# A change to a kernel

A Trainium2 kernel in Tile for eight cores. Each change is traced through the code before it is run; then its result is given, and at the end why.

## The reference

~~~python
import jax, jax.numpy as jnp
from jax import lax
import numpy as np
D_MODEL = 1024
BATCH = 1
SEQ = 1024
DEPTH = 1
D_MIX = D_MODEL
D_CONV = D_MIX // 2
D_RET = D_MIX - D_CONV
N_RET_HEADS = 4
RET_HEAD_DIM = D_RET // N_RET_HEADS
CONV_WIDTH = 31
CHUNK = 128
D_FF = ((8 * D_MODEL // 3 + 255) // 256) * 256
D_PLE = 256
ROPE_BASE = 10000.0
EPS = 1e-6
D_IN = 2 * D_CONV + 4 * D_RET
kernel_name = "hymba_conformer_retention_block"
def rmsnorm(x, w):
    xf = x.astype(jnp.float32)
    y = xf * lax.rsqrt(jnp.mean(xf * xf, axis=-1, keepdims=True) + EPS)
    return (y * w.astype(jnp.float32)).astype(x.dtype)
def layernorm(x, w, b):
    xf = x.astype(jnp.float32)
    mu = jnp.mean(xf, axis=-1, keepdims=True)
    var = jnp.mean(jnp.square(xf - mu), axis=-1, keepdims=True)
    y = (xf - mu) * lax.rsqrt(var + EPS)
    return (y * w.astype(jnp.float32) + b.astype(jnp.float32)).astype(x.dtype)
def rotary(t, pos):
    half = t.shape[-1] // 2
    freqs = ROPE_BASE ** (-jnp.arange(half, dtype=jnp.float32) / half)
    ang = pos[:, None] * freqs[None, :]
    cos = jnp.cos(ang)[None, :, None, :]
    sin = jnp.sin(ang)[None, :, None, :]
    t1, t2 = t[..., :half], t[..., half:]
    return jnp.concatenate([t1 * cos - t2 * sin, t1 * sin + t2 * cos], axis=-1)
def conformer_conv(u_a, u_b, dw_w, dw_b, ln_w, ln_b):
    u = u_a * jax.nn.sigmoid(u_b)
    y = lax.conv_general_dilated(
        u, dw_w[:, None, :].astype(u.dtype), window_strides=(1,),
        padding=[(CONV_WIDTH - 1, 0)],
        dimension_numbers=("NWC", "WIO", "NWC"),
        feature_group_count=D_CONV)
    y = y + dw_b
    y = layernorm(y, ln_w, ln_b)
    return jax.nn.silu(y)
def chunkwise_retention(q, k, v):
    b, s, h, dh = q.shape
    nc = s // CHUNK
    log_g = jnp.log(1.0 - 2.0 ** (-5.0 - jnp.arange(h, dtype=jnp.float32)))
    idx = jnp.arange(CHUNK, dtype=jnp.float32)
    rel = idx[:, None] - idx[None, :]
    decay_in = jnp.where(rel >= 0, jnp.exp(log_g[:, None, None] * jnp.maximum(rel, 0.0)), 0.0)
    q_decay = jnp.exp(log_g[:, None] * (idx + 1.0))[None, :, :, None]
    k_decay = jnp.exp(log_g[:, None] * (CHUNK - 1.0 - idx))[None, :, :, None]
    chunk_decay = jnp.exp(log_g * CHUNK)[None, :, None, None]
    def to_chunks(t):
        return t.reshape(b, nc, CHUNK, h, dh).transpose(1, 0, 3, 2, 4)
    def step(state, qkv):
        qc, kc, vc = qkv
        scores = jnp.einsum("bhid,bhjd->bhij", qc, kc) * decay_in[None]
        inner = jnp.einsum("bhij,bhjd->bhid", scores, vc)
        cross = jnp.einsum("bhid,bhde->bhie", qc, state) * q_decay
        new_state = state * chunk_decay + jnp.einsum("bhjd,bhje->bhde", kc * k_decay, vc)
        return new_state, inner + cross
    state0 = jnp.zeros((b, h, dh, dh), jnp.float32)
    _, out = lax.scan(step, state0, (to_chunks(q), to_chunks(k), to_chunks(v)))
    return out.transpose(1, 0, 3, 2, 4).reshape(b, s, h, dh)
def retention_group(hq, hk, hv, hg):
    b, s, _ = hq.shape
    shp = (b, s, N_RET_HEADS, RET_HEAD_DIM)
    pos = jnp.arange(s, dtype=jnp.float32)
    q = rotary(hq.reshape(shp).astype(jnp.float32), pos)
    k = rotary(hk.reshape(shp).astype(jnp.float32), pos) * (RET_HEAD_DIM ** -0.5)
    v = hv.reshape(shp).astype(jnp.float32)
    o = chunkwise_retention(q, k, v)
    o = o * lax.rsqrt(jnp.mean(o * o, axis=-1, keepdims=True) + EPS)
    o = o.reshape(b, s, D_RET).astype(hg.dtype)
    return jax.nn.silu(hg) * o
def setup_float32(seed: int = 0) -> dict:
    key = jax.random.key(0)
    ks = jax.random.split(key, 20)
    f32 = jnp.float32
    def nrm(k, shape, scale):
        return jax.random.normal(k, shape, f32) * scale
    def gain(k, shape):
        return 1.0 + 0.01 * jax.random.normal(k, shape, f32)
    L = DEPTH
    return {
        "x": nrm(ks[0], (BATCH, SEQ, D_MODEL), 1.0),
        "p": nrm(ks[1], (DEPTH, BATCH, SEQ, D_PLE), 1.0),
        "mix_pre_norm": gain(ks[2], (L, D_MODEL)),
        "w_in": nrm(ks[3], (L, D_MODEL, D_IN), D_MODEL ** -0.5),
        "conv_dw_w": nrm(ks[4], (L, CONV_WIDTH, D_CONV), CONV_WIDTH ** -0.5),
        "conv_dw_b": nrm(ks[5], (L, D_CONV), 0.01),
        "conv_ln_w": gain(ks[6], (L, D_CONV)),
        "conv_ln_b": nrm(ks[7], (L, D_CONV), 0.01),
        "w_out": nrm(ks[8], (L, D_MIX, D_MODEL), D_MIX ** -0.5),
        "mix_post_norm": gain(ks[9], (L, D_MODEL)),
        "ffn_pre_norm": gain(ks[10], (L, D_MODEL)),
        "w_ffn_gate": nrm(ks[11], (L, D_MODEL, D_FF), D_MODEL ** -0.5),
        "w_ffn_up": nrm(ks[12], (L, D_MODEL, D_FF), D_MODEL ** -0.5),
        "w_ffn_down": nrm(ks[13], (L, D_FF, D_MODEL), D_FF ** -0.5),
        "ffn_post_norm": gain(ks[14], (L, D_MODEL)),
        "w_ple_gate": nrm(ks[15], (L, D_MODEL, D_MODEL), D_MODEL ** -0.5),
        "w_ple_proj": nrm(ks[16], (L, D_PLE, D_MODEL), D_PLE ** -0.5),
        "ple_post_norm": gain(ks[17], (L, D_MODEL)),
    }
def reference_float32(x, p, mix_pre_norm, w_in, conv_dw_w, conv_dw_b, conv_ln_w, conv_ln_b,
              w_out, mix_post_norm, ffn_pre_norm, w_ffn_gate, w_ffn_up, w_ffn_down,
              ffn_post_norm, w_ple_gate, w_ple_proj, ple_post_norm):
    for i in range(DEPTH):
        h = rmsnorm(x, mix_pre_norm[i])
        u = h @ w_in[i]
        c0, c1 = D_CONV, 2 * D_CONV
        u_a, u_b = u[..., :c0], u[..., c0:c1]
        hq = u[..., c1:c1 + D_RET]
        hk = u[..., c1 + D_RET:c1 + 2 * D_RET]
        hv = u[..., c1 + 2 * D_RET:c1 + 3 * D_RET]
        hg = u[..., c1 + 3 * D_RET:]
        y_conv = conformer_conv(u_a, u_b, conv_dw_w[i], conv_dw_b[i], conv_ln_w[i], conv_ln_b[i])
        y_ret = retention_group(hq, hk, hv, hg)
        y = jnp.concatenate([y_conv, y_ret], axis=-1) @ w_out[i]
        x = x + rmsnorm(y, mix_post_norm[i])
        h = rmsnorm(x, ffn_pre_norm[i])
        f = (jax.nn.silu(h @ w_ffn_gate[i]) * (h @ w_ffn_up[i])) @ w_ffn_down[i]
        x = x + rmsnorm(f, ffn_post_norm[i])
        e = jax.nn.sigmoid(x @ w_ple_gate[i]) * (p[i].astype(x.dtype) @ w_ple_proj[i])
        x = x + rmsnorm(e, ple_post_norm[i])
    return x
_drawn_inputs = setup_float32
def setup_float32(seed=0):
    import zlib
    import numpy as np
    out = dict(_drawn_inputs(seed))
    spreads = {}
    factors = {'mix_pre_norm': 12.188,
     'conv_dw_b': 15.701,
     'conv_ln_w': 36.962,
     'conv_ln_b': 38.432,
     'mix_post_norm': 32.619,
     'ffn_pre_norm': 39.768,
     'ffn_post_norm': 175.449,
     'ple_post_norm': 200.0}
    for name, (base, spread) in spreads.items():
        noise = np.random.default_rng([zlib.crc32(name.encode()), seed]).standard_normal(out[name].shape)
        drawn = base * np.exp(spread * noise) if base else spread * noise
        out[name] = __import__('jax').numpy.asarray(drawn.astype(out[name].dtype))
    for name, factor in factors.items():
        out[name] = (out[name] * factor).astype(out[name].dtype)
    return out
def setup_inputs():
    return {k: jnp.asarray(v).astype(jnp.bfloat16) for k, v in setup_float32(0).items()}
def reference(**inputs):
    out = reference_float32(**{k: v.astype(jnp.float32) for k, v in inputs.items()})
    return jax.tree.map(lambda v: v.astype(jnp.bfloat16), out)
~~~

## The kernel

This version passes the check below.

~~~python
import contextlib
import numpy as np
import ml_dtypes
from concourse import bass, mybir
from concourse.replica_groups import get_cc_xor_peer_info
F32 = mybir.dt.float32
BF16 = mybir.dt.bfloat16
F16 = mybir.dt.float16
ACT = mybir.ActivationFunctionType
OP = mybir.AluOpType
EPS = 1e-6
GROUPS = [list(range(8))]
def input_shard_spec():
    heads = ("core_a", "core_b")
    return {"conv_dw_w": (None, None, heads), "conv_dw_b": (None, heads)}
def _tables():
    half = 64
    pos = np.arange(1024, dtype=np.float32)
    freqs = (10000.0 ** (-np.arange(half, dtype=np.float32) / half)).astype(np.float32)
    ang = pos[:, None] * freqs[None, :]
    cs = np.concatenate([np.cos(ang), np.sin(ang)], axis=1).astype(np.float32)
    cs = cs.reshape(2, 4, 128, 128).transpose(0, 2, 1, 3).astype(np.float16)
    tbl = np.zeros((8, 128, 10), np.float32)
    i = np.arange(512, dtype=np.float64).reshape(4, 128).T
    for core in range(8):
        h, hf = core // 2, core % 2
        g = 1.0 - 2.0 ** (-5.0 - h)
        tbl[core, :, 0:4] = g ** (-(i + 1.0)) * 128.0 ** -0.5
        tbl[core, :, 4:8] = EPS * g ** (-2.0 * (i + 1.0))
        tbl[core, :, 8] = hf * g ** 512.0
        tbl[core, :, 9] = hf
    ident = np.eye(128, dtype=np.float32)
    mask = np.triu(np.ones((128, 128), np.float32))
    return cs, tbl, ident, mask
def kernel(tc, ins, outs):
    nc = tc.nc
    cs_np, tbl_np, ident_np, mask_np = _tables()
    cs_d = nc.inline_tensor(cs_np, name="cs_tab")
    tbl_d = nc.inline_tensor(tbl_np, name="core_tab")
    im_d = nc.inline_tensor(np.concatenate(
        [ident_np.astype(ml_dtypes.bfloat16), mask_np.astype(ml_dtypes.bfloat16),
         ident_np.astype(np.float16).view(ml_dtypes.bfloat16)], axis=1), name="im_tab")
    pid = nc.sync.partition_id()
    half = nc.sync.snap(pid % 2)
    head = nc.sync.snap(pid // 2)
    gpid = nc.gpsimd.partition_id()
    gslot = nc.gpsimd.snap((gpid // 2) * 2)
    with tc.sbuf_pool(name="persist", bufs=1) as P, tc.sbuf_pool(name="stat", bufs=4) as ST, \
            tc.psum_pool(name="ps", bufs=2) as PS, tc.psum_pool(name="pacc", bufs=1) as PA:
        _body(tc, nc, ins, outs[0], P, ST, PS, PA, cs_d, tbl_d, im_d, pid, half, head, gslot)
def _body(tc, nc, ins, out, P, ST, PS, PA, cs_d, tbl_d, im_d, pid, half, head, gslot):
    ENG = mybir.EngineType
    sync_dep = mybir.DependencyInfo(mybir.DependencyClass.Sync, mybir.DependencyReason.DATA)
    t = {}
    t["stream"] = []
    def wload(o, i):
        stream = t["stream"]
        d = nc.sync.dma_start(out=o, in_=i)
        if len(stream) >= 4:
            tc.add_manual_dep(d.ins, stream[-4].ins.name, sync_dep, reason="bounded prefetch")
        stream.append(d)
    order = {ENG.PE, ENG.Activation, ENG.DVE, ENG.Pool}
    with tc.manual_schedule(engines=order):
        _phases(tc, nc, ins, P, ST, PS, PA, cs_d, tbl_d, im_d, pid, half, head, gslot, wload, t)
    allx, x4 = t["allx"], t["x4"]
    sets = [range(1, 3), range(4, 7), range(3, 8, 4)]
    kind = {r: i for i, q in enumerate(sets) for r in q}
    with tc.collective(replica_groups=GROUPS, shared_outs=[a[:] for a in allx], sems=6) as cc:
        for arm in tc.SwitchCoreId([ENG.Pool, ENG.SP, ENG.Activation]):
            rank = arm.logical % 8
            peer = get_cc_xor_peer_info(arm.logical, rank, node_id_4=arm.node_id_4)
            if rank != 0:
                for n in range(2):
                    cc.remote_dma(allx[n][:, rank, :], x4[n][:], remote_sem=cc.sems[3 * n + kind[rank]],
                                  pid=peer.peer_pid, routing_id=peer.peer_routing_id, dma_engine_mask=peer.peer_dma_mask)
            else:
                cc.wait_entry_barrier(synchronizes=[])
                masks = [get_cc_xor_peer_info(arm.logical + r, r, node_id_4=arm.node_id_4).peer_dma_mask for r in range(8)]
                count = [bin(q).count("1") for q in masks]
                for n in range(2):
                    for f, ranks in enumerate(sets):
                        cc.wait_inc(cc.sems[3 * n + f], sum(count[r] for r in ranks),
                                    acquire=[allx[n][:, ranks.start:ranks.stop:ranks.step, :]])
                out_v = out[0].rearrange("(p r) d -> p r d", r=8)
                pieces = [(None, n) for n in range(2)] + [(q, n) for n in range(2) for q in sets]
                for i, (q, n) in enumerate(pieces):
                    q = q or range(0, 1)
                    src = x4[n][:].unsqueeze(1) if q[0] == 0 else allx[n][:, q.start:q.stop:q.step, :]
                    eng = nc.sync if i % 2 == 0 else nc.scalar
                    eng.dma_start(out=out_v[:, q.start:q.stop:q.step, 512 * n:512 * n + 512], in_=src)
    t["pools"].close()
def _phases(tc, nc, ins, P, ST, PS, PA, cs_d, tbl_d, im_d, pid, half, head, gslot, wload, t):
    x, p = ins["x"], ins["p"]
    ds = bass.ds
    mm = nc.tensor.matmul
    V, A, G, T = nc.vector, nc.scalar, nc.gpsimd, nc.tensor
    im = P.tile([128, 384], BF16, name="im")
    ident = im[:, 0:128]
    mask = im[:, 128:256]
    ident16 = im[:, 256:384].bitcast(F16)
    tbl = P.tile([128, 10], F32, name="tbl")
    vecs_r = P.tile([64, 128], BF16, name="vecs_r")
    vecs = P.tile([128, 64], F32, name="vecs")
    expo = P.tile([128, 8], F32, name="expo")
    warm = P.tile([128, 1], F32, name="warm")
    wz = P.tile([128, 512], BF16, name="wz")
    ones_r = P.tile([1, 128], BF16, name="ones_r")
    bcr = P.tile([3, 1024], BF16, name="bcr")
    bc = P.tile([128, 3, 1024], BF16, name="bc")
    w_out = [P.tile([128, 8, 512], BF16, name=f"w_out{n}") for n in range(2)]
    w_g = P.tile([128, 8, 2816], BF16, name="w_g")
    w_u = P.tile([128, 8, 2816], BF16, name="w_u")
    w_pp = P.tile([128, 2, 1024], BF16, name="w_pp")
    xo = P.tile([128, 1024], BF16, name="xo")
    po = P.tile([128, 256], BF16, name="po")
    rc = [P.tile([128, 8, 32], F16, name=f"rc{i}") for i in range(2)]
    rr = P.tile([128, 8, 64], F16, name="rr")
    s_in = P.tile([128, 128], BF16, name="s_in")
    pproj = P.tile([128, 1024], F32, name="pproj")
    yT = P.tile([128, 4, 128], F16, name="yT")
    pT2 = P.tile([128, 2, 128], BF16, name="pT2")
    identf = P.tile([128, 128], F32, name="identf")
    ones_f = P.tile([128, 128], F32, name="ones_f")
    pj = [PA.tile([128, 512], F32, name=f"acc{n}") for n in range(2)]
    def keep_warm(n, ps):
        for _ in range(n):
            mm(ps[:], lhsT=wz[:, 0:128], rhs=wz[:], start=True, stop=True)
    def hs(n):
        return slice(512 * n, 512 * n + 512)
    def bcast_mm(i, n, tag):
        ps = PS.tile([128, 512], F32, name=tag)
        mm(ps[:], lhsT=ident[0:i + 1, i:i + 1].broadcast_to([i + 1, 128]), rhs=bcr[0:i + 1, hs(n)], start=True, stop=True)
        return ps
    def bcast(i, n, tag):
        ps = bcast_mm(i, n, tag)
        A.copy(bc[:, i, hs(n)], ps[:])
    with tc.sbuf_pool(name="ph1", bufs=1) as Q, tc.sbuf_pool(name="ph1r", bufs=2) as QR, \
            tc.collective(replica_groups=GROUPS, shared_outs=[rc[0][:], rc[1][:], s_in[:], rr[:], w_out[0][:], w_out[1][:]], sems=6) as cc:
        xs = Q.tile([128, 4, 1024], BF16, name="xs")
        xh = Q.tile([32, 1024], BF16, name="xh")
        w_in = Q.tile([128, 8, 6, 128], BF16, name="w_in")
        cs16 = Q.tile([128, 4, 128], F16, name="cs16")
        cs = Q.tile([128, 4, 128], F32, name="cs")
        G.memset(expo[:], -0.5)
        wpp_v = ins["w_ple_proj"][0].rearrange("(k p) c -> p k c", p=128)
        A.dma_start(out=im[:], in_=im_d[:, :])
        A.dma_start(out=w_pp[:, 0, :], in_=wpp_v[:, 0, :])
        A.dma_start(out=vecs_r[0:8, :], in_=ins["mix_pre_norm"][0, :].rearrange("(k p) -> k p", p=128))
        A.dma_start(out=vecs_r[25:56, :], in_=ins["conv_dw_w"][0, :, :])
        A.dma_start(out=vecs_r[24:25, :], in_=ins["conv_dw_b"][:, :])
        G.dma_start(out=vecs_r[8:16, :], in_=ins["ffn_pre_norm"][0, :].rearrange("(k p) -> k p", p=128))
        G.dma_start(out=vecs_r[16:20, :], in_=ins["conv_ln_w"][0, :].rearrange("(k p) -> k p", p=128))
        G.dma_start(out=vecs_r[20:24, :], in_=ins["conv_ln_b"][0, :].rearrange("(k p) -> k p", p=128))
        G.dma_start(out=bcr[0:1, :], in_=ins["mix_post_norm"][0:1, :])
        for c in range(4):
            nc.sync.dma_start(out=xs[:, c, :], in_=x[0, ds(half * 512 + c * 128, 128), :])
        w_in_v = ins["w_in"][0].rearrange("(k p) (s c) -> p k s c", p=128, c=512)
        SLOT = {"b": 0, "a": 1, "k": 2, "v": 3, "q": 4, "g": 5}
        for nm, s in (("b", 1), ("a", 0), ("k", 3), ("v", 4), ("q", 2), ("g", 5)):
            nc.sync.dma_start(out=w_in[:, :, SLOT[nm], :], in_=w_in_v[:, :, s, ds(head * 128, 128)])
            if nm == "b":
                nc.sync.dma_start(out=xh[:], in_=x[0, ds(half * 480, 32), :])
            if nm == "a":
                nc.sync.dma_start(out=tbl[:], in_=tbl_d[ds(pid, 1), :, :].rearrange("o p c -> (o p) c"))
            if nm == "v":
                nc.sync.dma_start(out=cs16[:], in_=cs_d[ds(half, 1), :, :, :].rearrange("o p c f -> (o p) c f"))
        nc.sync.dma_start(out=po[:], in_=p[0, 0].rearrange("(q r) d -> q r d", r=8)[:, ds(pid, 1), :].rearrange("q o d -> q (o d)"))
        nc.sync.dma_start(out=xo[:], in_=x[0].rearrange("(q r) d -> q r d", r=8)[:, ds(pid, 1), :].rearrange("q o d -> q (o d)"))
        wo_v = ins["w_out"][0].rearrange("(k p) c -> p k c", p=128)
        wload(w_pp[:, 1, :], wpp_v[:, 1, :])
        for n in range(2):
            wload(w_out[n][:, ds(half * 4, 4), :], wo_v[:, ds(half * 4, 4), hs(n)])
        wg_v = ins["w_ffn_gate"][0].rearrange("(k p) c -> p k c", p=128)
        wu_v = ins["w_ffn_up"][0].rearrange("(k p) c -> p k c", p=128)
        for j in range(0, 2816, 512):
            e = min(j + 512, 2816)
            kn = 1024 // (e - j)
            for w, v in ((w_g, wg_v), (w_u, wu_v)):
                for k in range(0, 8, kn):
                    wload(w[:, k:k + kn, j:e], v[:, k:k + kn, j:e])
        V.memset(wz[:], 0.0)
        A.activation(warm[:], expo[:, 0:1], ACT.Silu)
        G.memset(ones_r[:], 1.0)
        G.memset(ones_f[:], 1.0)
        sst = Q.tile([128, 5], F32, name="sst")
        rs = Q.tile([128, 5], F32, name="rs")
        G.memset(sst[:], 1.0)
        on16 = Q.tile([128, 128], F16, name="on16")
        onesb = Q.tile([128, 128], BF16, name="onesb")
        epst = Q.tile([64, 1], F32, name="epst")
        G.memset(on16[:], 1.0 / 512)
        G.memset(onesb[:], 1.0)
        G.memset(epst[:], EPS)
        G.tensor_copy(identf[:], ident)
        for i, nm in enumerate(("ffn_post_norm", "ple_post_norm")):
            G.dma_start(out=bcr[i + 1:i + 2, :], in_=ins[nm][0:1, :])
        keep_warm(7, pj[0])
        xT = Q.tile([128, 8, 544], BF16, name="xT")
        w16 = w_in[:].rearrange("p k s c -> p (k s c)").bitcast(F16).rearrange("p (k s c) -> p k s c", s=6, c=128)
        vb = Q.tile([128, 8], BF16, name="vb")
        rsb = Q.tile([128, 2, 4], BF16, name="rsb")
        dgr = Q.tile([128, 2, 4, 128], BF16, name="dgr")
        dgh = Q.tile([32, 32], F32, name="dgh")
        v05 = Q.tile([128, 31], F32, name="v05")
        def transp_in(src, n, off):
            tp = PS.tile([128, 8, 128], BF16, name="tp")
            for k in range(8):
                T.transpose(tp[:, k, 0:n], src[:, k * 128:(k + 1) * 128], ident[0:n, 0:n])
            V.tensor_copy(xT[:, :, off:off + n], tp[:, :, 0:n])
        def sumsq(c, src, n):
            junk = QR.tile([128, 1024], BF16, name="junk1")
            A.activation(junk[0:n, :], src, ACT.Square, scale=1.0 / 32, accum_out=sst[0:n, c:c + 1])
        def rs_pow(lo, hi):
            G.tensor_scalar(rs[:, lo:hi], sst[:, lo:hi], EPS, None, op0=OP.add)
            G.tensor_tensor(rs[:, lo:hi], rs[:, lo:hi], expo[:, lo:hi], op=OP.pow)
        def scale_w(nm, k0, k1):
            V.tensor_tensor(w16[:, k0:k1, SLOT[nm], :], w_in[:, k0:k1, SLOT[nm], :],
                            vb[:, k0:k1].unsqueeze(2).broadcast_to([128, k1 - k0, 128]), op=OP.mult)
        def scale_w_act(nm, lo, hi):
            for k in range(lo, hi):
                A.activation(w16[:, k, SLOT[nm], :], w_in[:, k, SLOT[nm], :], ACT.Copy, scale=vecs[:, k:k + 1])
        def scale_w_pool(nm, lo, hi):
            for k in range(lo, hi):
                G.tensor_scalar(w16[:, k, SLOT[nm], :], w_in[:, k, SLOT[nm], :], vecs[:, k:k + 1], 1.0, op0=OP.mult, op1=OP.mult)
        transp_in(xs[:, 0, :], 128, 32)
        sumsq(0, xs[:, 0, :], 128)
        transp_in(xs[:, 1, :], 128, 160)
        sumsq(1, xs[:, 1, :], 128)
        transp_in(xs[:, 2, :], 128, 288)
        sumsq(2, xs[:, 2, :], 128)
        vps = PS.tile([128, 64], BF16, name="B")
        T.transpose(vps[:, 0:56], vecs_r[0:56, :], ident[0:56, 0:56])
        V.tensor_copy(vb[:], vps[:, 0:8])
        V.tensor_copy(vecs[:, 0:56], vps[:, 0:56])
        V.tensor_scalar(v05[:], vps[:, 25:56], 0.5, None, op0=OP.mult)
        transp_in(xs[:, 3, :], 128, 416)
        sumsq(3, xs[:, 3, :], 128)
        NP = 24
        diag = Q.tile([128, NP, 128], BF16, name="diag")
        def diags(lo, hi):
            for j in range(lo, hi):
                G.tensor_scalar(diag[:, j, :], ident, vecs[:, 25 + j:26 + j], 0.5, op0=OP.mult, op1=OP.mult)
        diags(0, 3)
        scale_w("b", 0, 2)
        scale_w_act("b", 4, 8)
        scale_w("b", 2, 4)
        transp_in(xh[:], 32, 0)
        rs_pow(0, 4)
        diags(3, 4)
        scale_w("a", 0, 4)
        scale_w("a", 4, 8)
        sumsq(4, xh[:], 32)
        rs_pow(4, 5)
        V.tensor_copy(rsb[:, 0, :], rs[:, 0:4])
        V.tensor_tensor(rsb[:, 1, :], rs[:, 0:4], rsb[:, 0, :], op=OP.subtract)
        for i in range(2):
            V.tensor_tensor(dgr[:, i, :, :], ident.unsqueeze(1).broadcast_to([128, 4, 128]),
                            rsb[:, i, :].unsqueeze(2).broadcast_to([128, 4, 128]), op=OP.mult)
        V.tensor_scalar(dgh[:], identf[0:32, 0:32], rs[0:32, 4:5], tbl[0:32, 9:10], op0=OP.mult, op1=OP.mult)
        u = Q.tile([128, 544], F16, name="u")
        th = Q.tile([128, 544], F32, name="th")
        bb = Q.tile([128, 544], F32, name="bb")
        aa = Q.tile([128, 544], F32, name="aa")
        rb = Q.tile([128, 544], F32, name="rb")
        psb, psa = pj
        for ps, s in ((psb, 0), (psa, 1)):
            for k in range(8):
                mm(ps[:], lhsT=w16[:, k, s, :], rhs=xT[:, k, 32:544], start=(k == 0), stop=(k == 7))
        rps = PS.tile([128, 512], F32, name="B")
        for i in range(2):
            mm(rps[:], lhsT=onesb[:], rhs=dgr[:, i, :, :].rearrange("p c f -> p (c f)"), start=(i == 0), stop=(i == 1))
        psh = PS.tile([128, 64], F32, name="B")
        for s in range(2):
            for k in range(8):
                mm(psh[:, 32 * s:32 * s + 32], lhsT=w16[:, k, s, :], rhs=xT[:, k, 0:32], start=(k == 0), stop=(k == 7))
        rph = PS.tile([128, 32], F32, name="tp")
        mm(rph[:], lhsT=ones_f[0:32, :], rhs=dgh[:], start=True, stop=True)
        scale_w_act("k", 0, 8)
        scale_w("v", 0, 4)
        scale_w("v", 4, 8)
        V.tensor_tensor(cs[:], cs16[:], rs[:, 0:4].unsqueeze(2).broadcast_to([128, 4, 128]), op=OP.mult)
        A.copy(rb[:, 32:544], rps[:])
        A.copy(rb[:, 0:32], rph[:])
        V.tensor_tensor(bb[:, 32:544], psb[:], rb[:, 32:544], op=OP.mult)
        V.tensor_tensor(bb[:, 0:32], psh[:, 0:32], rb[:, 0:32], op=OP.mult)
        A.activation(th[:], bb[:], ACT.Tanh, scale=0.5)
        V.tensor_tensor(aa[:, 32:544], psa[:], rb[:, 32:544], op=OP.mult)
        V.tensor_tensor(aa[:, 0:32], psh[:, 32:64], rb[:, 0:32], op=OP.mult)
        V.scalar_tensor_tensor(u[:], th[:], 1.0, aa[:], op0=OP.add, op1=OP.mult)
        vr = Q.tile([128, 4], F32, name="vr")
        V.tensor_tensor(vr[:], rs[:, 0:4], tbl[:, 0:4], op=OP.mult)
        diags(4, 14)
        scale_w_pool("q", 4, 8)
        diags(14, NP)
        scale_w_act("q", 0, 4)
        scale_w_act("g", 0, 4)
        k_rot = Q.tile([128, 4, 128], F16, name="k_rot")
        q_rot = Q.tile([128, 4, 128], F16, name="q_rot")
        v_sc = Q.tile([128, 4, 128], BF16, name="v_sc")
        sg = Q.tile([128, 4, 128], F32, name="sg")
        kT = Q.tile([128, 4, 128], F16, name="kT")
        qT = Q.tile([128, 4, 128], F16, name="qT")
        pT = Q.tile([128, 4, 128], BF16, name="pT")
        s_bf = Q.tile([128, 4, 128], BF16, name="s_bf")
        s0 = Q.tile([128, 128], BF16, name="s0")
        sso = Q.tile([128, 4], F32, name="sso")
        yr = Q.tile([128, 8, 64], F16, name="yr")
        rrv = rr[:].rearrange("p (g h) f -> p g (h f)", h=2)
        def proj2(c, slot):
            ps = PS.tile([128, 2, 2, 128], F32, name="A")
            for i in range(2):
                proj_half(ps, i, c, slot)
            return ps
        def proj_half(ps, i, c, slot):
            for k in range(8):
                mm(ps[:, i, :, :].rearrange("p a f -> p (a f)"), lhsT=xT[:, k, 32 + (c + i) * 128:160 + (c + i) * 128],
                   rhs=w16[:, k, slot:slot + 2, :].rearrange("p s c -> p (s c)"), start=(k == 0), stop=(k == 7))
        def rotary(ps, c, dst):
            src = ps[:, :, 0, :].rearrange("p b (h f) -> p b h f", f=64)
            a = QR.tile([128, 2, 2, 64], F32, name="rot_a")
            b = QR.tile([128, 2, 2, 64], F32, name="rot_b")
            V.tensor_tensor(a[:], src, cs[:, c:c + 2, 0:64].unsqueeze(2).broadcast_to([128, 2, 2, 64]), op=OP.mult)
            V.tensor_tensor(b[:], src, cs[:, c:c + 2, 64:128].unsqueeze(2).broadcast_to([128, 2, 2, 64]), op=OP.mult)
            V.tensor_tensor(dst[:, c:c + 2, 0:64], a[:, :, 0, :], b[:, :, 1, :], op=OP.subtract)
            V.tensor_tensor(dst[:, c:c + 2, 64:128], a[:, :, 1, :], b[:, :, 0, :], op=OP.add)
        def transp2(src, dst, c):
            tp = PS.tile([128, 2, 128], F16, name="tp")
            for i in range(2):
                T.transpose(tp[:, i, :], src[:, c + i, :], ident16)
            A.copy(dst[:, c:c + 2, :], tp[:])
        def v_scale(ps, c):
            for i in range(2):
                A.activation(v_sc[:, c + i, :], ps[:, i, 1, :], ACT.Copy, scale=vr[:, c + i:c + i + 1])
        def silus(ps, c):
            for i in range(2):
                A.activation(sg[:, c + i, :], ps[:, i, 1, :], ACT.Silu, scale=rs[:, c + i:c + i + 1])
        def scores(c):
            sc = PS.tile([128, 2, 128], F32, name="B")
            for i in range(2):
                mm(sc[:, i, :], lhsT=kT[:, c + i, :], rhs=qT[:, c + i, :], start=True, stop=True)
            V.tensor_tensor(pT[:, c:c + 2, :], sc[:], mask.unsqueeze(1).broadcast_to([128, 2, 128]), op=OP.mult)
        def o_mm(c):
            o_ps = PS.tile([128, 2, 128], F32, name="A")
            for i in range(2):
                mm(o_ps[:, i, :], lhsT=pT[:, c + i, :], rhs=v_sc[:, c + i, :], start=True, stop=False)
                if c + i > 0:
                    mm(o_ps[:, i, :], lhsT=qT[:, c + i, :], rhs=s_bf[:, c + i - 1, :], start=False, stop=False)
                mm(o_ps[:, i, :], lhsT=qT[:, c + i, :], rhs=s0[:], start=False, stop=True)
            return o_ps
        def o_stat(o_ps, c):
            for i in range(2):
                junk = QR.tile([128, 128], BF16, name="junk2")
                A.activation(junk[:], o_ps[:, i, :], ACT.Square, scale=128.0 ** -0.5, accum_out=sso[:, c + i:c + i + 1])
            G.tensor_tensor(sso[:, c:c + 2], sso[:, c:c + 2], tbl[:, 4 + c:6 + c], op=OP.add)
            G.tensor_tensor(sso[:, c:c + 2], sso[:, c:c + 2], expo[:, 0:2], op=OP.pow)
        def o_out(o_ps, c):
            on = QR.tile([128, 2, 128], F16, name="on")
            for i in range(2):
                V.scalar_tensor_tensor(on[:, i, :], o_ps[:, i, :], sso[:, c + i:c + i + 1], sg[:, c + i, :], op0=OP.mult, op1=OP.mult)
            return on
        def o_transp(on, c):
            tp = PS.tile([128, 2, 128], F16, name="tp")
            for i in range(2):
                T.transpose(tp[:, i, :], on[:, i, :], ident16)
            A.copy(yr[:, :, 16 * c:16 * c + 32], tp[:].rearrange("p i (q s) -> p s (i q)", s=8))
        NG, NV = 0, 31 - NP
        accs = [Q.tile([128, 256], F32, name=f"acc_dve{i}") for i in range(2)]
        ycs = [Q.tile([128, 8, 32], F16, name=f"yc{i}") for i in range(2)]
        cps = [PA.tile([128, 256], F32, name=f"acc{i}") for i in range(2)]
        def uv(j, h):
            return u[:, 2 + j + 256 * h:258 + j + 256 * h]
        def taps(h, lo, hi):
            for j in range(lo, hi):
                mm(cps[h][:], lhsT=diag[:, j, :], rhs=uv(j, h), start=(j == 0), stop=(j == NP - 1))
        def etaps(eng, lo, hi, h):
            for j in range(lo, hi):
                if j == NP:
                    eng.tensor_scalar(accs[h][:], uv(j, h), v05[:, j:j + 1], vecs[:, 24:25], op0=OP.mult, op1=OP.add)
                else:
                    eng.scalar_tensor_tensor(accs[h][:], uv(j, h), v05[:, j:j + 1], accs[h][:], op0=OP.mult, op1=OP.add)
        def vtaps(lo, hi):
            for j in range(NP + NG + lo, NP + NG + hi):
                for h in range(2):
                    etaps(V, j, j + 1, h)
        def conv_send(h):
            V.tensor_tensor(ycs[h][:], cps[h][:].rearrange("p (f s) -> p s f", s=8), accs[h][:].rearrange("p (f s) -> p s f", s=8), op=OP.add)
            cc.remote_dma_broadcast_einops(rc[h][:], ycs[h][:], remote_sem=cc.sems[h], rearrange="R p S f -> S p R f")
            cc.wait_inc(cc.sems[h], 16, acquire=[rc[h][:]])
        for j in range(NP, NP + NG):
            for h in range(2):
                etaps(G, j, j + 1, h)
        ln = [{}, {}]
        def ln_a(h):
            r = ln[h]
            r["v"] = rc[h][:].rearrange("p (g h) f -> p g (h f)", h=2)
            gram = PS.tile([64, 66], F32, name="B")
            r["mu"] = PS.tile([128, 1, 64], F32, name="A")
            for g in range(4):
                mm(gram[:, 64:65], lhsT=r["v"][:, g, :], rhs=on16[:, 0:1], start=(g == 0), stop=(g == 3))
            for g in range(4):
                mm(gram[:, 0:64], lhsT=r["v"][:, g, :], rhs=r["v"][:, g, :], start=(g == 0), stop=(g == 3))
            for g in range(4):
                mm(r["mu"][:, 0, :], lhsT=on16[:], rhs=r["v"][:, g, :], start=(g == 0), stop=(g == 3))
            mc = QR.tile([64, 1], F32, name="mc")
            m2 = QR.tile([64, 1], F32, name="m2")
            e2 = QR.tile([64, 1], F32, name="e2")
            vv = QR.tile([64, 1], F32, name="vv")
            jg = QR.tile([128, 128], BF16, name="junk2")
            V.tensor_copy(mc[:], gram[:, 64:65])
            V.scalar_tensor_tensor(jg[0:64, 0:64], gram[:, 0:64], 1.0 / 512, identf[0:64, 0:64], op0=OP.mult, op1=OP.mult, accum_out=e2[:])
            V.tensor_scalar(m2[:], mc[:], mc[:], -EPS, op0=OP.mult, op1=OP.add)
            V.scalar_tensor_tensor(vv[:], e2[:], m2[:], epst[:], op0=OP.subtract, op1=OP.max)
            r["rsl"] = QR.tile([64, 1], F32, name="rsl")
            G.tensor_tensor(r["rsl"][:], vv[:], expo[0:64, 0:1], op=OP.pow)
        def ln_e(h):
            r = ln[h]
            r["cen"] = bb[:, 256 * h:256 * h + 256].rearrange("p (g f) -> p g f", g=4)
            V.tensor_tensor(r["cen"], r["v"], r["mu"][:].broadcast_to([128, 4, 64]), op=OP.subtract)
        def ln_g(h):
            r = ln[h]
            dgl = r["dgl"] = QR.tile([64, 64], F32, name="dgl")
            V.tensor_scalar(dgl[:], identf[0:64, 0:64], r["rsl"][:], None, op0=OP.mult)
        def ln_c(h):
            r = ln[h]
            r["rlb"] = PS.tile([128, 1, 64], F32, name="B")
            mm(r["rlb"][:, 0, :], lhsT=ones_f[0:64, :], rhs=r["dgl"][:], start=True, stop=True)
        def ln_n(h):
            r = ln[h]
            r["nrm"] = rb[:, 256 * h:256 * h + 256].rearrange("p (g f) -> p g f", g=4)
            V.tensor_tensor(r["nrm"], r["cen"], r["rlb"][:].broadcast_to([128, 4, 64]), op=OP.mult)
        def ln_d(h):
            nrm = ln[h]["nrm"]
            for g in range(4):
                A.activation(yT[:, g, :].rearrange("p (h x f) -> p h x f", h=2, x=2)[:, :, h, :],
                             nrm[:, g, :].rearrange("p (h f) -> p h f", h=2), ACT.Silu,
                             scale=vecs[:, 16 + g:17 + g], bias=vecs[:, 20 + g:21 + g])
        kv0 = proj2(0, 2)
        scale_w("g", 4, 8)
        rotary(kv0, 0, k_rot)
        v_scale(kv0, 0)
        vtaps(0, 1)
        kv2 = proj2(2, 2)
        v_scale(kv2, 2)
        rotary(kv2, 2, k_rot)
        qg0 = proj2(0, 4)
        transp2(k_rot, kT, 0)
        s_ps = PS.tile([128, 4, 128], F32, name="B")
        for r in (3, 0, 1, 2):
            for c in range(r + 1):
                mm(s_ps[:, r, :], lhsT=k_rot[:, c, :], rhs=v_sc[:, c, :], start=(c == 0), stop=(c == r))
        A.copy(s_bf[:], s_ps[:])
        for arm in tc.SwitchCoreId([mybir.EngineType.Pool]):
            peer = get_cc_xor_peer_info(arm.logical, 1, node_id_4=arm.node_id_4)
            back = get_cc_xor_peer_info(arm.logical ^ 1, 1, node_id_4=arm.node_id_4)
            cc.remote_dma(s_in[:], s_bf[:, 3, :], remote_sem=cc.sems[2], pid=peer.peer_pid,
                          routing_id=peer.peer_routing_id, dma_engine_mask=peer.peer_dma_mask)
            cc.wait_inc(cc.sems[2], bin(back.peer_dma_mask).count("1"), acquire=[s_in[:]])
        rotary(qg0, 0, q_rot)
        silus(qg0, 0)
        vtaps(1, 3)
        qg2 = PS.tile([128, 2, 2, 128], F32, name="A")
        proj_half(qg2, 0, 2, 4)
        transp2(k_rot, kT, 2)
        proj_half(qg2, 1, 2, 4)
        transp2(q_rot, qT, 0)
        taps(0, 0, 3)
        rotary(qg2, 2, q_rot)
        scores(0)
        silus(qg2, 2)
        G.tensor_scalar(s0[:], s_in[:], tbl[:, 8:9], None, op0=OP.mult)
        for arm in tc.SwitchCoreId([mybir.EngineType.Pool]):
            mine = arm.logical % 2 * 4
            peer = get_cc_xor_peer_info(arm.logical, 1, node_id_4=arm.node_id_4)
            for n in range(2):
                cc.remote_dma(w_out[n][:, mine:mine + 4, :], w_out[n][:, mine:mine + 4, :], remote_sem=cc.sems[4 + n],
                              pid=peer.peer_pid, routing_id=peer.peer_routing_id, dma_engine_mask=peer.peer_dma_mask)
        taps(0, 3, 11)
        transp2(q_rot, qT, 2)
        vtaps(3, 4)
        taps(0, 11, 16)
        scores(2)
        o0 = o_mm(0)
        o_stat(o0, 0)
        vtaps(4, 6)
        taps(0, 16, NP)
        o2 = o_mm(2)
        o_stat(o2, 2)
        for arm in tc.SwitchCoreId([mybir.EngineType.Pool]):
            other = 4 - arm.logical % 2 * 4
            back = get_cc_xor_peer_info(arm.logical ^ 1, 1, node_id_4=arm.node_id_4)
            for n in range(2):
                cc.wait_inc(cc.sems[4 + n], bin(back.peer_dma_mask).count("1"), acquire=[w_out[n][:, other:other + 4, :]])
        on0 = o_out(o0, 0)
        vtaps(6, NV)
        taps(1, 0, 10)
        o_transp(on0, 0)
        conv_send(0)
        on2 = o_out(o2, 2)
        taps(1, 10, NP)
        kw = PA.tile([128, 512], F32, name="acc0")
        conv_send(1)
        o_transp(on2, 2)
        cc.remote_dma_broadcast_einops(rr[:], yr[:], remote_sem=cc.sems[3], rearrange="R p S f -> S p R f")
        cc.wait_inc(cc.sems[3], 16, acquire=[rr[:]])
        tpp = PS.tile([128, 2, 128], BF16, name="tp")
        for k in range(2):
            T.transpose(tpp[:, k, :], po[:, 128 * k:128 * k + 128], ident)
        V.tensor_copy(pT2[:], tpp[:])
        keep_warm(1, kw)
        ln_a(0)
        ln_e(0)
        keep_warm(2, kw)
        bcast(0, 0, "tp")
        bcast(0, 1, "tp")
        ln_g(0)
        ln_a(1)
        ln_c(0)
        ln_n(0)
        ln_d(0)
        ln_e(1)
        yacc = [PA.tile([128, 512], F32, name="acc0"), PA.tile([128, 256], F32, name="acc1"), PS.tile([128, 256], F32, name="A")]
        yparts = [(yacc[0][:], 0, 512), (yacc[1][:], 512, 768), (yacc[2][:], 768, 1024)]
        def wo(half_k, g0, g1, parts, first, last):
            for g in range(g0, g1):
                lhsT = yT[:, g, :] if half_k == 0 else rrv[:, g, :]
                for ps, c0, c1 in parts:
                    o = c0 % 512
                    mm(ps, lhsT=lhsT, rhs=w_out[c0 // 512][:, 4 * half_k + g, o:o + c1 - c0],
                       start=(first and g == 0), stop=(last and g == 3))
        wo(1, 0, 2, yparts, True, False)
        ln_g(1)
        ln_c(1)
        ln_n(1)
        ln_d(1)
        wo(1, 2, 4, yparts, True, False)
        wo(0, 0, 2, yparts, False, True)
        for part in yparts:
            wo(0, 2, 4, [part], False, True)
    pools = contextlib.ExitStack()
    t["pools"] = pools
    Q = pools.enter_context(tc.sbuf_pool(name="ph2", bufs=1))
    QR = pools.enter_context(tc.sbuf_pool(name="ph2r", bufs=2))
    w_d1 = Q.tile([128, 14, 1024], BF16, name="w_d1")
    w_d = [w_d1[:, f, :] for f in range(14)] + [w_u[:, f, 0:1024] for f in range(8)]
    wd_v = ins["w_ffn_down"][0].rearrange("(k p) c -> p k c", p=128)
    for j in range(14):
        wload(w_d1[:, j, :], wd_v[:, j, :])
    w_pg = w_g[:, :, 0:1024]
    def pow_rs(parts, eps):
        t0 = ST.tile([128, 1], F32, name="t0")
        G.tensor_scalar(t0[:], parts[0][:], eps, None, op0=OP.add)
        for q in parts[1:]:
            G.tensor_tensor(t0[:], t0[:], q[:], op=OP.add)
        r = ST.tile([128, 1], F32, name="r")
        G.tensor_tensor(r[:], t0[:], expo[:, 0:1], op=OP.pow)
        return r
    def row_stat(src, n=512, scale=1.0 / 32):
        s = ST.tile([128, 1], F32, name="ssy")
        j1 = QR.tile([128, 512], BF16, name="junk")
        A.activation(j1[:, 0:n], src, ACT.Square, scale=scale, accum_out=s[:])
        return s
    wf = Q.tile([128, 8], F32, name="wf")
    G.tensor_scalar(wf[:], vecs[:, 8:16], 1.0 / 64, None, op0=OP.mult)
    yw = Q.tile([128, 1024], F16, name="yw")
    ssy = [row_stat(ps, c1 - c0, 1.0 / 512) for ps, c0, c1 in yparts]
    for ps, c0, c1 in yparts:
        V.scalar_tensor_tensor(yw[:, c0:c1], ps, 1.0 / 16, bc[:, 0, c0:c1], op0=OP.mult, op1=OP.mult)
    tps = [PS.tile([128, 4, 128], F32, name="tp") for _ in range(2)]
    def residual_t(src, idn, first):
        for b in range(2):
            for k in range(4):
                c = 512 * b + 128 * k
                mm(tps[b][:, k, :], lhsT=src[:, c:c + 128], rhs=idn, start=(first and k == 0), stop=(not first and k == 3))
    residual_t(xo, ident, True)
    bcast(1, 0, "B")
    bcast(1, 1, "B")
    ppj = [PA.tile([128, 512], F32, name=f"acc{n}") for n in range(2)]
    for n in range(2):
        for k in range(2):
            mm(ppj[n][:], lhsT=pT2[:, k, :], rhs=w_pp[:, k, hs(n)], start=(k == 0), stop=(k == 1))
    r1 = pow_rs(ssy, EPS / 256)
    dg1 = Q.tile([128, 128], F16, name="dg1")
    V.tensor_scalar(dg1[:], identf[:], r1[:], None, op0=OP.mult)
    residual_t(yw, dg1[:], False)
    h2T = Q.tile([128, 8, 128], F16, name="h2T")
    for k in range(4):
        A.activation(h2T[:, k, :], tps[0][:, k, :], ACT.Copy, scale=wf[:, k:k + 1])
    V.tensor_tensor(h2T[:, 4:8, :], tps[1][:], wf[:, 4:8].unsqueeze(2).broadcast_to([128, 4, 128]), op=OP.mult)
    x2 = Q.tile([128, 1024], F16, name="x2")
    for n in range(2):
        V.scalar_tensor_tensor(x2[:, hs(n)], yw[:, hs(n)], r1[:], xo[:, hs(n)], op0=OP.mult, op1=OP.add)
    ssx = [row_stat(x2[:, hs(n)]) for n in range(2)]
    for n in range(2):
        A.mul(pproj[:, hs(n)], ppj[n][:], 0.5)
    r2 = pow_rs(ssx, EPS)
    dg2 = Q.tile([128, 128], F32, name="dg2")
    V.tensor_scalar(dg2[:], identf[:], r2[:], 64.0, op0=OP.mult, op1=OP.mult)
    r2b = Q.tile([128, 1, 128], F32, name="r2b")
    ppw = Q.tile([128, 1024], F32, name="ppw")
    dps = [PA.tile([128, 512], F32, name=f"acc{n}") for n in range(2)]
    nf = 22
    hid = Q.tile([128, 22, 128], F16, name="hid")
    groups = [(j, min(j + 4, nf)) for j in range(0, nf, 4)]
    for (j, e) in groups:
        gp = PS.tile([128, 4, 128], F32, name="A")
        up = PS.tile([128, 4, 128], F32, name="B")
        korder = ((0,), (1,), (4, 5, 6, 7), (2, 3)) if j == 0 else (range(8),)
        for w, ps in ((w_g, gp), (w_u, up)):
            split = len(korder) > 1 and w is w_g
            for ks in korder if split else (range(8),):
                for f in range(j, e):
                    for k in ks:
                        mm(ps[:, f - j, :], lhsT=w[:, k, 128 * f:128 * f + 128], rhs=h2T[:, k, :],
                           start=(k == 0 and (f == j or not split)), stop=(k == 3 and f == e - 1 if split else k == 7))
            if j == 0 and w is w_u:
                r2p = PS.tile([128, 128], F32, name="tp")
                mm(r2p[:], lhsT=ones_f[:], rhs=dg2[:], start=True, stop=True)
                A.copy(r2b[:, 0, :], r2p[:])
        w = e - j
        r2x = r2b[:].broadcast_to([128, w, 128])
        gn = QR.tile([128, 4, 128], F32, name="gn")
        V.tensor_tensor(gn[:, 0:w, :], gp[:, 0:w, :], r2x, op=OP.mult)
        A.activation(gn[:, 0:w, :], gn[:, 0:w, :], ACT.Silu)
        un = QR.tile([128, 4, 128], F32, name="un")
        V.tensor_tensor(un[:, 0:w, :], up[:, 0:w, :], r2x, op=OP.mult)
        V.scalar_tensor_tensor(hid[:, j:e, :], gn[:, 0:w, :], 1.0 / 64, un[:, 0:w, :], op0=OP.mult, op1=OP.mult)
        if j == 4:
            wpg_v = ins["w_ple_gate"][0].rearrange("(k p) c -> p k c", p=128)
            for i in range(8):
                wload(w_u[:, i, 0:1024], wd_v[:, 14 + i, :])
            for n in range(2):
                for i in range(0, 8, 2):
                    wload(w_g[:, i:i + 2, hs(n)], wpg_v[:, i:i + 2, hs(n)])
    dlast = PS.tile([128, 256], F32, name="A")
    dparts = [(dps[0][:], 0, 512), (dps[1][:, 0:256], 512, 768), (dlast[:], 768, 1024)]
    for lo, hi in [(f, f + 2) for f in range(0, 18, 2)] + [(18, 22)]:
        for ps, c0, c1 in dparts:
            for f in range(lo, hi):
                mm(ps, lhsT=hid[:, f, :], rhs=w_d[f][:, c0:c1], start=(f == 0), stop=(f == nf - 1))
    fw = Q.tile([128, 1024], F16, name="fw")
    ssf = []
    for ps, c0, c1 in dparts:
        ssf.append(row_stat(ps, c1 - c0, 1.0 / 512))
        V.scalar_tensor_tensor(fw[:, c0:c1], ps, 1.0 / 16, bc[:, 1, c0:c1], op0=OP.mult, op1=OP.mult)
    tps = [PS.tile([128, 4, 128], F32, name="tp") for _ in range(2)]
    residual_t(x2, ident16, True)
    bcast(2, 0, "B")
    bcast(2, 1, "B")
    wps = PS.tile([128, 512], F32, name="A")
    keep_warm(2, wps)
    r3 = pow_rs(ssf, EPS / 4096 / 256)
    G.tensor_tensor(ppw[:], pproj[:], bc[:, 2, :], op=OP.mult)
    dg3 = Q.tile([128, 128], BF16, name="dg3")
    V.tensor_scalar(dg3[:], identf[:], r3[:], None, op0=OP.mult)
    residual_t(fw, dg3[:], False)
    x3T = Q.tile([128, 8, 128], BF16, name="x3T")
    for k in (0, 2):
        A.copy(x3T[:, k:k + 2, :], tps[0][:, k:k + 2, :])
    V.tensor_copy(x3T[:, 4:8, :], tps[1][:])
    x3 = Q.tile([128, 1024], F32, name="x3")
    for n in range(2):
        V.scalar_tensor_tensor(x3[:, hs(n)], fw[:, hs(n)], r3[:], x2[:, hs(n)], op0=OP.mult, op1=OP.add)
    parts = [(0, 256), (256, 512), (512, 832), (832, 1024)]
    eps_ = [PS.tile([128, c1 - c0], F32, name=tag) for tag, (c0, c1) in zip("AABB", parts)]
    for ka, kb in ((0, 2), (2, 8)):
        for ps, (c0, c1) in zip(eps_, parts):
            for k in range(ka, kb):
                mm(ps[:], lhsT=x3T[:, k, :], rhs=w_pg[:, k, c0:c1], start=(k == 0), stop=(k == 7))
    ew = ppw
    tn = Q.tile([128, 1024], F32, name="tn")
    en = Q.tile([128, 1024], F32, name="en")
    sse = [None] * 4
    def gate(i):
        c0, c1 = parts[i]
        A.activation(tn[:, c0:c1], eps_[i][:], ACT.Tanh, scale=0.5)
        V.scalar_tensor_tensor(en[:, c0:c1], tn[:, c0:c1], 1.0, pproj[:, c0:c1], op0=OP.add, op1=OP.mult)
    def gate_sq(i):
        c0, c1 = parts[i]
        sse[i] = row_stat(en[:, c0:c1], c1 - c0)
    def gate_w(c0, c1):
        V.scalar_tensor_tensor(ew[:, c0:c1], tn[:, c0:c1], 1.0, ppw[:, c0:c1], op0=OP.add, op1=OP.mult)
    gate(0)
    gate_w(0, 256)
    gate(1)
    gate_sq(0)
    gate_w(256, 512)
    gate(2)
    gate_sq(1)
    gate(3)
    gate_sq(2)
    s1 = ST.tile([128, 1], F32, name="ssy")
    j2 = QR.tile([128, 512], BF16, name="junk")
    c0, c1 = parts[3]
    V.scalar_tensor_tensor(j2[:, 0:c1 - c0], en[:, c0:c1], 1.0 / 1024, en[:, c0:c1], op0=OP.mult, op1=OP.mult, accum_out=s1[:])
    sse[3] = s1
    gate_w(512, 1024)
    r4 = pow_rs(sse, EPS)
    x4 = [Q.tile([128, 512], BF16, name=f"x4{n}") for n in range(2)]
    for n in range(2):
        V.scalar_tensor_tensor(x4[n][:], ew[:, hs(n)], r4[:], x3[:, hs(n)], op0=OP.mult, op1=OP.add)
    t["x4"], t["allx"] = x4, w_out
~~~

## The check

Each version is built for the chip and then run in the instruction-level simulator with its race detector on. The run must end, and the outputs must be finite and agree with the reference within bounds. A version can fail by a data race, a semaphore race, a deadlock, NaN or inf, wrong values, a read of memory that it has not written, or a refusal by the build. The simulator fills memory that was never written with NaN and refuses most reads of bytes that still belong to an earlier tile. Tile gives a tile its slot at its first write; tiles of one tag take their slots in the order in which the code first writes them, while other ready work may be reordered; a deadlock over slots is found when the kernel is built.

## Change 1, to the kernel above

~~~diff
--- before.py
+++ after.py
@@ -202,14 +202,15 @@
         dgr = Q.tile([128, 2, 4, 128], BF16, name="dgr")
         dgh = Q.tile([32, 32], F32, name="dgh")
         v05 = Q.tile([128, 31], F32, name="v05")
+        rb = Q.tile([128, 544], F32, name="rb")
+        rb16 = rb[:].bitcast(BF16)
         def transp_in(src, n, off):
             tp = PS.tile([128, 8, 128], BF16, name="tp")
             for k in range(8):
                 T.transpose(tp[:, k, 0:n], src[:, k * 128:(k + 1) * 128], ident[0:n, 0:n])
             V.tensor_copy(xT[:, :, off:off + n], tp[:, :, 0:n])
         def sumsq(c, src, n):
-            junk = QR.tile([128, 1024], BF16, name="junk1")
-            A.activation(junk[0:n, :], src, ACT.Square, scale=1.0 / 32, accum_out=sst[0:n, c:c + 1])
+            A.activation(rb16[0:n, 0:1024], src, ACT.Square, scale=1.0 / 32, accum_out=sst[0:n, c:c + 1])
         def rs_pow(lo, hi):
             G.tensor_scalar(rs[:, lo:hi], sst[:, lo:hi], EPS, None, op0=OP.add)
             G.tensor_tensor(rs[:, lo:hi], rs[:, lo:hi], expo[:, lo:hi], op=OP.pow)
@@ -235,7 +236,7 @@
         V.tensor_scalar(v05[:], vps[:, 25:56], 0.5, None, op0=OP.mult)
         transp_in(xs[:, 3, :], 128, 416)
         sumsq(3, xs[:, 3, :], 128)
-        NP = 24
+        NP, NG = 21, 5
         diag = Q.tile([128, NP, 128], BF16, name="diag")
         def diags(lo, hi):
             for j in range(lo, hi):
@@ -261,7 +262,6 @@
         th = Q.tile([128, 544], F32, name="th")
         bb = Q.tile([128, 544], F32, name="bb")
         aa = Q.tile([128, 544], F32, name="aa")
-        rb = Q.tile([128, 544], F32, name="rb")
         psb, psa = pj
         for ps, s in ((psb, 0), (psa, 1)):
             for k in range(8):
@@ -293,7 +293,6 @@
         scale_w_pool("q", 4, 8)
         diags(14, NP)
         scale_w_act("q", 0, 4)
-        scale_w_act("g", 0, 4)
         k_rot = Q.tile([128, 4, 128], F16, name="k_rot")
         q_rot = Q.tile([128, 4, 128], F16, name="q_rot")
         v_sc = Q.tile([128, 4, 128], BF16, name="v_sc")
@@ -363,7 +362,8 @@
             for i in range(2):
                 T.transpose(tp[:, i, :], on[:, i, :], ident16)
             A.copy(yr[:, :, 16 * c:16 * c + 32], tp[:].rearrange("p i (q s) -> p s (i q)", s=8))
-        NG, NV = 0, 31 - NP
+        NV = 31 - NP - NG
+        pacc = Q.tile([128, 512], F32, name="pacc")
         accs = [Q.tile([128, 256], F32, name=f"acc_dve{i}") for i in range(2)]
         ycs = [Q.tile([128, 8, 32], F16, name=f"yc{i}") for i in range(2)]
         cps = [PA.tile([128, 256], F32, name=f"acc{i}") for i in range(2)]
@@ -374,7 +374,7 @@
                 mm(cps[h][:], lhsT=diag[:, j, :], rhs=uv(j, h), start=(j == 0), stop=(j == NP - 1))
         def etaps(eng, lo, hi, h):
             for j in range(lo, hi):
-                if j == NP:
+                if j == NP + NG:
                     eng.tensor_scalar(accs[h][:], uv(j, h), v05[:, j:j + 1], vecs[:, 24:25], op0=OP.mult, op1=OP.add)
                 else:
                     eng.scalar_tensor_tensor(accs[h][:], uv(j, h), v05[:, j:j + 1], accs[h][:], op0=OP.mult, op1=OP.add)
@@ -386,9 +386,17 @@
             V.tensor_tensor(ycs[h][:], cps[h][:].rearrange("p (f s) -> p s f", s=8), accs[h][:].rearrange("p (f s) -> p s f", s=8), op=OP.add)
             cc.remote_dma_broadcast_einops(rc[h][:], ycs[h][:], remote_sem=cc.sems[h], rearrange="R p S f -> S p R f")
             cc.wait_inc(cc.sems[h], 16, acquire=[rc[h][:]])
-        for j in range(NP, NP + NG):
+        prods = {}
+        def prod(lo, hi):
+            for j in range(NP + lo, NP + hi):
+                prods[j] = QR.tile([128, 512], F32, name="prod")
+                A.activation(prods[j][:], u[:, 2 + j:514 + j], ACT.Copy, scale=v05[:, j:j + 1])
+        def padd(lo, hi):
+            for j in range(NP + lo, NP + hi):
+                G.tensor_tensor(pacc[:], prods[j - 1][:] if j == NP + 1 else pacc[:], prods[j][:], op=OP.add)
+        def join():
             for h in range(2):
-                etaps(G, j, j + 1, h)
+                V.tensor_tensor(accs[h][:], accs[h][:], pacc[:, 256 * h:256 * h + 256], op=OP.add)
         ln = [{}, {}]
         def ln_a(h):
             r = ln[h]
@@ -438,9 +446,14 @@
         scale_w("g", 4, 8)
         rotary(kv0, 0, k_rot)
         v_scale(kv0, 0)
+        scale_w_act("g", 0, 4)
         vtaps(0, 1)
         kv2 = proj2(2, 2)
         v_scale(kv2, 2)
+        prod(0, 2)
+        padd(1, 2)
+        prod(2, 3)
+        padd(2, 3)
         rotary(kv2, 2, k_rot)
         qg0 = proj2(0, 4)
         transp2(k_rot, kT, 0)
@@ -457,11 +470,13 @@
             cc.wait_inc(cc.sems[2], bin(back.peer_dma_mask).count("1"), acquire=[s_in[:]])
         rotary(qg0, 0, q_rot)
         silus(qg0, 0)
+        prod(3, 4)
         vtaps(1, 3)
         qg2 = PS.tile([128, 2, 2, 128], F32, name="A")
         proj_half(qg2, 0, 2, 4)
         transp2(k_rot, kT, 2)
         proj_half(qg2, 1, 2, 4)
+        prod(4, 5)
         transp2(q_rot, qT, 0)
         taps(0, 0, 3)
         rotary(qg2, 2, q_rot)
@@ -474,15 +489,16 @@
             for n in range(2):
                 cc.remote_dma(w_out[n][:, mine:mine + 4, :], w_out[n][:, mine:mine + 4, :], remote_sem=cc.sems[4 + n],
                               pid=peer.peer_pid, routing_id=peer.peer_routing_id, dma_engine_mask=peer.peer_dma_mask)
-        taps(0, 3, 11)
+        padd(3, 5)
+        taps(0, 3, 8)
         transp2(q_rot, qT, 2)
         vtaps(3, 4)
-        taps(0, 11, 16)
+        taps(0, 8, 12)
         scores(2)
         o0 = o_mm(0)
         o_stat(o0, 0)
-        vtaps(4, 6)
-        taps(0, 16, NP)
+        vtaps(4, NV)
+        taps(0, 12, 17)
         o2 = o_mm(2)
         o_stat(o2, 2)
         for arm in tc.SwitchCoreId([mybir.EngineType.Pool]):
@@ -491,12 +507,13 @@
             for n in range(2):
                 cc.wait_inc(cc.sems[4 + n], bin(back.peer_dma_mask).count("1"), acquire=[w_out[n][:, other:other + 4, :]])
         on0 = o_out(o0, 0)
-        vtaps(6, NV)
-        taps(1, 0, 10)
+        join()
+        taps(0, 17, NP)
+        taps(1, 0, 8)
         o_transp(on0, 0)
         conv_send(0)
         on2 = o_out(o2, 2)
-        taps(1, 10, NP)
+        taps(1, 8, NP)
         kw = PA.tile([128, 512], F32, name="acc0")
         conv_send(1)
         o_transp(on2, 2)
~~~

### Trace

1. Hunks in order.
 - `rb` moves up, next to `v05`, and gains a BF16 view `rb16`.
 - `sumsq` writes its scratch to `rb16[0:n, 0:1024]`; the rotating tag `junk1` goes.
 - `NP, NG = 21, 5`; `diag` becomes [128, 21, 128]; the later `rb` line goes.
 - `scale_w_act("g", 0, 4)` leaves its place before the retention tiles.
 - `NV = 31 - NP - NG`; new `pacc` [128, 512] F32.
 - `etaps` initialises at `j == NP + NG`.
 - The empty GpSimd tap loop is replaced by `prod` (ScalarE, tag `prod`, two slots), `padd` (GpSimd) and `join` (VectorE).
 - `scale_w_act("g", 0, 4)` reappears after `v_scale(kv0, 0)`, and `prod`/`padd` calls are placed.
 - `taps`, `vtaps` and `join` are re-split.

2. Tap coverage. PE taps on half 0: 0-2, 3-7, 8-11, 12-16, 17-20, which is 21, with `start` at 0 and `stop` at `NP - 1` = 20. Half 1: 0-7, then 8-20. Products: `prod(0,2)` gives j = 21, 22; `(2,3)` 23; `(3,4)` 24; `(4,5)` 25. VectorE: `NV` = 5, and `vtaps` (0,1), (1,3), (3,4), (4,5) give j = 26, 27-28, 29, 30. That is 31 taps once each. `diags(0,3)`, `(3,4)`, `(4,14)`, `(14,21)` fill exactly the 21 diagonals.

3. Do the product columns match? `uv(j, h)` is `2 + j + 256h` to `258 + j + 256h`. `prod` takes `u[:, 2 + j:514 + j]`, 512 columns; for j = 21 it is 23:535, for j = 25 it is 27:539, inside 544. Column 256h of a product is `uv(j, h)` column 0, and `join` adds `pacc[:, 256 * h:256 * h + 256]` to `accs[h]`. The scale `v05[:, j:j + 1]` carries the same 0.5 that `diags` puts in by its second scalar. The bias is added once, at j = 26. Values agree.

4. Is `pacc` written before read? `padd(1,2)` runs j = 22, which equals `NP + 1`, so it takes `prods[21]` in place of `pacc` and adds `prods[22]`. `padd(2,3)` adds 23; `padd(3,5)` adds 24 and 25. No earlier read exists, and `join` follows the last addition in code order, so Tile's RAW tracking supplies the wait. GpSimd works only on SBUF F32 here, which the Trainium skill's GPSIMD page allows; PSUM is not involved.

5. Can the two `prod` slots deadlock?
 - j = 21 takes slot 0 and 22 slot 1.
 - j = 23 needs slot 0, freed by `padd(1,2)`, which stands ahead of `prod(2,3)` and needs only products already issued.
 - j = 24 needs slot 1, freed by that same `padd(1,2)`.
 - j = 25 needs slot 0 after `padd(2,3)`, which reads 23.
 - `padd(3,5)` comes after both.
 GpSimd work ahead of `padd(1,2)` includes `diags`, `scale_w_pool` and the earlier memsets and powers; none of it waits on ScalarE products. The `s0` line, which waits for a remote `s_in`, lies after `padd(2,3)`, so it holds up only `padd(3,5)`. The peer sends `s_in` from `s_bf`, whose ScalarE copy sits after `prod(2,3)`; that needs only local `padd(1,2)`. No cycle runs through the cores.

6. `join` on VectorE waits for `padd(3,5)`. That precedes both `o_stat` GpSimd pairs in GpSimd order, and `join` stands after `on0`, which already waits for the first pair. Products 24 and 25 precede on ScalarE the `transp2(q_rot, qT, 0)` copy, and need no later VectorE result. `conv_send(0)` comes after `join` and after `taps(0, 17, NP)`, so `accs` and `cps[0]` are complete; half 1 completes before `conv_send(1)`. The new `kw` tile under `acc0` is first written after `conv_send(0)`, the reader of `cps[0]`, as its tag requires.

7. Does the moved `scale_w_act("g", 0, 4)` arrive before its reader? The first reader of slot 5 is `proj2(0, 4)`, with `slot:slot + 2` = 4:6; `proj2(0, 2)` and `proj2(2, 2)` read 2:4. The call precedes `qg0 = proj2(0, 4)`. On ScalarE it follows `v_scale(kv0, 0)`, which needs only kv0 from PE. PE next computes kv2 without it, then waits for it at qg0. Tag A holds kv0 and kv2; qg0 needs kv0's slot, released by the rotary and `v_scale`, both earlier. Closed.

8. Does `rb` as scratch harm anything? `rb` is 544 F32, 2176 bytes, so the BF16 view has 1088 elements and 1024 fit. The five `sumsq` writes and the two `A.copy` writes are all ScalarE, in code order; Tile tracks the overlap within the one tile. No line reads the scratch. VectorE reads `rb[:, 32:544]` and `rb[:, 0:32]` after the copies that replace them. The earlier view-width change relies on `bitcast` scaling the last dimension; the other bitcasts keep 2-byte width, so the printed lines do not show this form working.

9. Space changes: minus 4096 for `junk1`, plus 4096 for `prod`, plus 2048 for `pacc`, minus 768 for `diag`: +1280. The persistent pool adds up to 132940 bytes: `w_g` and `w_u` 90112, `w_out` 16384, `bc` 6144, `w_pp` and `pproj` 8192, the remainder 12108. `ph1` is 68008: `w_in` 12288, `xT` 8704, `xs` 8192, the four 544-wide F32 tiles 8704, `diag` 5376, the rest 24744. `ph1r` is 10280: `prod` 4096, rotary scratch 4096, the rest 2088. The `stat` tiles add 48. Total 211276. Rounding small tiles to 32 bytes adds about 790, giving about 212064, under about 212,800 by roughly 700 bytes. It fits on these figures, narrowly; `ph2` is smaller and unchanged.

10. Weighing: coverage, slots, moved write and ordering all close. The riskiest new access is ScalarE's reuse of a `prod` slot while GpSimd may still read it; it is closed by Tile, whose release of a tile depends on all its accessors, here `padd(1,2)` for products 23 and 24 and `padd(2,3)` for product 25. Residual doubt rests on the narrow SBUF margin and the width-changing bitcast, either of which would show as a build refusal. The forecast is a pass.

Verdict before the run: it passes the check (chance of passing: 83 in 100).

### Result

The version passed the check.

## Why change 1 passed

A near version gave wrong values:

~~~text
AssertionError: relative error 2.949156e-01 > 2e-2
assert 0.2949156252149699 < 0.02
~~~

From that version to this one:

~~~diff
--- before.py
+++ after.py
@@ -203,4 +203,6 @@
         dgh = Q.tile([32, 32], F32, name="dgh")
         v05 = Q.tile([128, 31], F32, name="v05")
+        rb = Q.tile([128, 544], F32, name="rb")
+        rb16 = rb[:].bitcast(BF16)
         def transp_in(src, n, off):
             tp = PS.tile([128, 8, 128], BF16, name="tp")
@@ -209,5 +211,5 @@
             V.tensor_copy(xT[:, :, off:off + n], tp[:, :, 0:n])
         def sumsq(c, src, n):
-            A.activation(w_u[0:n, 7, 1792:2816], src, ACT.Square, scale=1.0 / 32, accum_out=sst[0:n, c:c + 1])
+            A.activation(rb16[0:n, 0:1024], src, ACT.Square, scale=1.0 / 32, accum_out=sst[0:n, c:c + 1])
         def rs_pow(lo, hi):
             G.tensor_scalar(rs[:, lo:hi], sst[:, lo:hi], EPS, None, op0=OP.add)
@@ -261,5 +263,4 @@
         bb = Q.tile([128, 544], F32, name="bb")
         aa = Q.tile([128, 544], F32, name="aa")
-        rb = Q.tile([128, 544], F32, name="rb")
         psb, psa = pj
         for ps, s in ((psb, 0), (psa, 1)):
~~~

The place most easily broken is the scratch that `sumsq` writes: ScalarE needs a full output although only `accum_out` is wanted, so whatever lies there is destroyed. Here it is `rb16[0:n, 0:1024]`. Nothing useful is in `rb` yet. Its real contents come later in code order, from `A.copy(rb[:, 32:544], rps[:])` and `A.copy(rb[:, 0:32], rph[:])`, so Tile keeps that order and the first VectorE reads see the copies.

The near version differs only in this target: `w_u[0:n, 7, 1792:2816]`. The `wload` loop that fills `w_u` from `wu_v` stands above the `sumsq` calls. Tile therefore orders the load first and the squares after it. The accesses are properly ordered, which agrees with a value error rather than a race report. No later load restores those columns: the reuse of `w_u` writes only `0:1024`. The up projection then reads `w[:, k, 128 * f:128 * f + 128]` with squares of x in place of weights at k = 7 for f = 14 to 21. The values are finite but wrong, which fits the relative error of 0.2949 against 2e-2. The message names no tensor, but the printed diff changes nothing else of effect.

The deciding rule comes from the code and Tile's tracked write-after-write order: a later write to a loaded buffer wins.

On a chip. No chip run of this version is shown, and a pass in the simulator leaves that open.

The trace in hindsight. The forecast was right. Step 8 decided it for the scratch: it established that no line reads the squares and that the copies replace them before VectorE reads `rb`. Steps 2 to 7 close the new tap path.

Step 5 is false in "it holds up only padd(3,5)": in GpSimd order the two `tensor_tensor` pairs of `o_stat(o0, 0)` and `o_stat(o2, 2)` also follow the `s0` line. The no-cycle finding stands.

The byte sums of step 9 recount: 132940 + 68008 + 10280 + 48 = 211276, and 788 more for padding gives 212064. The pass settles both open doubts, the narrow space and the F32-to-BF16 `bitcast`. No step rested on left-out lines.

To carry over. When a discarded elementwise output is pointed at an existing buffer, check in code order that nothing loaded there earlier is still to be read, and that the buffer's real contents are written after the last scratch write.
